# A change to a kernel

A Trainium2 kernel in Tile. Each change is traced through the code before it is run; then its result is given, and at the end why.

## The inputs

From the reference program:

~~~python
D_MODEL = 1024
BATCH = 1
SEQ = 512
DEPTH = 2
GRID_W = 64
CTX_LEN = 256
N_BRANCH = 4
BRANCH_W = D_MODEL // 2
CONV_W = 3
MLSTM_HEADS = 4
MLSTM_HD = BRANCH_W // MLSTM_HEADS
MLSTM_CHUNK = 64
POOL_WINDOWS = (2, 4, 8, 16)
POOL_GW = BRANCH_W // len(POOL_WINDOWS)
ATT_HEAD_DIM = 64
ATT_Q_HEADS = BRANCH_W // ATT_HEAD_DIM
ATT_KV_HEADS = 2
ATT_WINDOW = 128
ATT_BLOCK = 128
ROPE_BASE = 10000.0
SC_W = BRANCH_W
D_FF = 2816
EPS = 1e-6
SPLITS = (BRANCH_W, BRANCH_W, BRANCH_W, BRANCH_W, 4 * MLSTM_HEADS,
          BRANCH_W,
          ATT_Q_HEADS * ATT_HEAD_DIM, ATT_KV_HEADS * ATT_HEAD_DIM, ATT_KV_HEADS * ATT_HEAD_DIM,
          SC_W, SC_W, SC_W,
          N_BRANCH * D_MODEL)
IN_WIDTH = sum(SPLITS)
kernel_name = 'hybrid_mlstm_pool_swa_conv_diffusion_block'
_drawn_inputs = setup_inputs
def setup_inputs(seed: int = 0) -> dict:
    key = jax.random.key(seed)
    ks = jax.random.split(key, 20)
    D = D_MODEL
    nrm = lambda k, shape, s: jax.random.normal(k, shape, jnp.float32) * s
    x = nrm(ks[0], (BATCH, SEQ, D), 1.0)
    c = nrm(ks[1], (BATCH, D), 1.0)
    ctx = nrm(ks[2], (BATCH, CTX_LEN, D), 1.0)
    c_ctx = nrm(ks[3], (D,), 1.0)
    w_mod = nrm(ks[4], (DEPTH, D, 6 * D), 0.5 * D ** -0.5)
    b_mod = nrm(ks[5], (DEPTH, 6 * D), 0.01)
    norm_g = 1.0 + nrm(ks[6], (DEPTH, 4, D), 0.05)
    w_in = nrm(ks[7], (DEPTH, D, IN_WIDTH), D ** -0.5)
    mlstm_qk_conv = nrm(ks[8], (DEPTH, CONV_W, 2 * BRANCH_W), CONV_W ** -0.5)
    in_bias = nrm(ks[9], (DEPTH, 2, MLSTM_HEADS), 0.1)
    f_bias = jnp.linspace(3.0, 6.0, MLSTM_HEADS)[None, None] + nrm(ks[10], (DEPTH, 2, MLSTM_HEADS), 0.1)
    mlstm_gate_bias = jnp.concatenate([in_bias, f_bias], axis=1)
    pool_w = nrm(ks[11], (DEPTH, len(POOL_WINDOWS), POOL_GW, POOL_GW), POOL_GW ** -0.5)
    pool_scale = 1.0 + nrm(ks[12], (DEPTH, BRANCH_W), 0.05)
    attn_sink = nrm(ks[13], (DEPTH, ATT_Q_HEADS), 0.5)
    sconv_w = nrm(ks[14], (DEPTH, CONV_W, SC_W), CONV_W ** -0.5)
    w_branch = nrm(ks[15], (DEPTH, N_BRANCH, BRANCH_W, D), BRANCH_W ** -0.5)
    w_out = nrm(ks[16], (DEPTH, D, D), D ** -0.5)
    ffn_up = nrm(ks[17], (DEPTH, D, 2 * D_FF), D ** -0.5)
    ffn_conv = nrm(ks[18], (DEPTH, CONV_W, 2 * D_FF), CONV_W ** -0.5)
    ffn_down = nrm(ks[19], (DEPTH, D_FF, D), D_FF ** -0.5)
    return {'x': x, 'c': c, 'ctx': ctx, 'c_ctx': c_ctx, 'w_mod': w_mod, 'b_mod': b_mod, 'norm_g': norm_g,
            'w_in': w_in, 'mlstm_qk_conv': mlstm_qk_conv, 'mlstm_gate_bias': mlstm_gate_bias,
            'pool_w': pool_w, 'pool_scale': pool_scale, 'attn_sink': attn_sink, 'sconv_w': sconv_w,
            'w_branch': w_branch, 'w_out': w_out, 'ffn_up': ffn_up, 'ffn_conv': ffn_conv, 'ffn_down': ffn_down}
def setup_inputs(seed=0):
    import zlib
    import numpy as np
    out = dict(_drawn_inputs(seed))
    spreads = {}
    factors = {}
    for name, (base, spread) in spreads.items():
        noise = np.random.default_rng([zlib.crc32(name.encode()), seed]).standard_normal(out[name].shape)
        drawn = base * np.exp(spread * noise) if base else spread * noise
        out[name] = jnp.asarray(drawn.astype(out[name].dtype))
    for name, factor in factors.items():
        out[name] = (out[name] * factor).astype(out[name].dtype)
    return out
~~~

## The kernel

This version passes the check below. Parts that the changes do not touch are left out, as marked.

~~~python
import math
from itertools import cycle
from contextlib import ExitStack
import concourse.bass as bass
import concourse.tile as tile
from concourse import mybir
from concourse.bass import ds, ts
from concourse._compat import with_exitstack
F32 = mybir.dt.float32
F32R = mybir.dt.float32r
AF = mybir.ActivationFunctionType
ALU = mybir.AluOpType
AX = mybir.AxisListType
PSUM = bass.MemoryType.PSUM
P = 128
ARENA = 121 * 256
RATE_GATES = (1, 1.2)
RATE_MOD = 0.25
# ... lines 19 to 29 stand in the diff
TC = 256
T = 768
NT = 6
HM = 4
DFF = 2816
NF = DFF // P
EPS = 1e-6
O_Q, O_K, O_V, O_O, O_G, O_P = 0, 512, 1024, 1536, 2048, 2064
O_AQ, O_AK, O_AV = 2576, 3088, 3216
O_S9, O_S10, O_S11, O_BG = 3344, 3856, 4368, 4880
@with_exitstack
def block_kernel(
    ctx: ExitStack,
    tc: tile.TileContext,
    x,
    c,
    ctx_in,
    c_ctx,
    w_mod,
# ... lines 49 to 59 left out
    ffn_up,
    ffn_conv,
    ffn_down,
# ... lines 63 to 68 left out
):
    nc = tc.nc
    PE, ACT, DVE, POOL = nc.tensor, nc.scalar, nc.vector, nc.gpsimd
    uid = [0]
    def nm(s):
        uid[0] += 1
        return f"{s}_{uid[0]}"
# ... lines 76 to 79 left out
    class Arena:
# ... lines 81 to 84 left out
        def take(self, n, top=False):
            n = (n + 7) // 8 * 8
            if top:
# ... lines 88 to 90 left out
                off = f[0] + f[1]
                self.free = [f for f in self.free if f[1] > 0]
                return off, n
            best = None
            runs, i = [], 0
            while i < len(self.free):
# ... lines 97 to 99 left out
                runs.append((i, k, sum(f[1] for f in self.free[i : k + 1])))
                i = k + 1
            for i0, k0, run in runs:
                for i in range(i0, k0 + 1):
                    size, age = 0, 0
                    for k in range(i, k0 + 1):
                        size += self.free[k][1]
                        age = max(age, self.free[k][2])
                        if size >= n:
                            inside = self.free[i][0] > self.free[i0][0]
                            key = (inside, run > n, run, age)
# ... lines 111 to 116 left out
            off = self.free[i][0]
            end = off + n
            rest = [[max(f[0], end), f[0] + f[1] - max(f[0], end), f[2]] for f in self.free[i : k + 1]]
            self.free[i : k + 1] = [f for f in rest if f[1] > 0]
            return off, n
        def give(self, off, n):
            self.clock += 1
            self.free.append([off, n, self.clock])
            self.free.sort()
    class Pool:
        def __init__(self, top=False):
            self.tags = {}
            self.top = top
        def tile(self, shape, dt, tag, name=None, bufs=1):
            n = math.prod(shape[1:])
            slots = self.tags.setdefault(tag, [])
            if len(slots) < bufs:
                s = arena.take(n, self.top)
            else:
                s = slots.pop(0)
                assert s[1] >= n, tag
            slots.append(s)
            return at(name, shape, dt, arena.base + 4 * s[0])
        def place(self, tag):
            return arena.base + 4 * self.tags[tag][-1][0]
        def release(self, *tags):
            for tg in tags or list(self.tags):
                for s in self.tags.pop(tg):
                    arena.give(*s)
    RAW, WH = 5, 3
    words = 2 * KC * T + (RAW + WH) * 1024 + ARENA
# ... lines 148 to 150 left out
    def at(name, shape, dt, off):
        return nc.alloc_sbuf_tensor_at(nm(name), shape, dt, offset=off).ap()
    UH = at("UH", [P, KC, T], F32R, base)
    UL = at("UL", [P, KC, T], F32R, base + 4 * KC * T)
    ring = base + 8 * KC * T
    arena = Arena(ring + 4096 * (RAW + WH), ARENA)
    slots = {
        "raw": [ring + 4096 * i for i in range(RAW)],
        "wh": [ring + 4096 * (RAW + i) for i in range(WH)],
    }
    def slot(kind):
        s = slots[kind].pop(0)
        slots[kind].append(s)
        return s
    def more_slots(raw):
        for _ in range(raw):
            slots["raw"].append(arena.base + 4 * arena.take(1024)[0])
    class Lent:
        def __init__(self, **counts):
            self.got = []
            for kind, n in counts.items():
# ... lines 172 to 178 stand in the diff
                slots[kind].remove(off)
                arena.give(*piece)
    ps_ = {"mm": 2, "b2": 1, "b1": 2, "pool": tc.alloc_tile_pool(name="psum", bufs=1, space=PSUM)}
    def pst(tag, w):
        return ps_["pool"].tile([P, w], F32, tag=tag, name=nm(tag), bufs=ps_[tag])
    def mm():
        return pst("mm", 1024)
    def b2():
        return pst("b2", 1024)
    def b1():
        return pst("b1", 512)
    def small(tag, n, bufs):
        return perm.tile([P, n], F32, tag=tag, name=nm(tag), bufs=bufs)
    crow = t(perm, [16, P], "crow")
    nc.sync.dma_start(crow[0:8, :], c.rearrange("o (k q) -> (o k) q", q=P))
    nc.scalar.dma_start(crow[8:16, :], c_ctx.rearrange("(k q) -> k q", q=P))
    ident = t(perm, [P, P], "ident")
    nc.scalar.dma_start(ident, k_ident)
    mhalf = t(perm, [P, 1], "mhalf")
    POOL.memset(mhalf, -0.5)
    sel = t(perm, [P, 2, 2], "sel")
    POOL.memset(sel, 0.0)
    POOL.memset(sel[:, 0, 0:1], 1.0)
    POOL.memset(sel[:, 1, 1:2], 1.0)
    selr = t(perm, [P, 2, 2], "selr", F32R)
    ACT.copy(selr, sel)
    lnc = t(perm, [P, 1], "lnc")
    POOL.memset(lnc, -0.5 * math.log(P) - 2.0 * math.log(2.0))
    one = t(perm, [P, 1], "one")
    POOL.memset(one, 1.0)
# ... lines 209 to 212 left out
    cc = t(perm, [P, 2, KC], "cc")
    DVE.tensor_copy(cc.rearrange("p v k -> p (v k)"), cps[:, 0:16])
    cth = t(perm, [P, 2, KC], "cth")
    ACT.activation(cth, cc, AF.Tanh, scale=0.5)
    DVE.scalar_tensor_tensor(cth, cth, 1.0, cc, op0=ALU.add, op1=ALU.mult)
    sc = t(perm, [P, KC, 2], "sc")
# ... lines 219 to 223 left out
    rows_d = [tc.dram_tile([8, 1544], F32, name=f"rows{i}") for i in range(2)]
    def split(raw):
        raw, off = raw
        h = at("wh", [P, 1024], F32R, slot("wh"))
        lo = at("wl", [P, 1024], F32R, off)
        ACT.copy(h, raw)
        POOL.tensor_sub(lo, raw, h.bitcast(F32))
        return h, lo
    def load(src, k):
        off = slot("raw")
        raw = at("raw", [P, 1024], F32, off)
        nc.sync.dma_start(raw.rearrange("p (k c) -> p k c", k=k), src)
        return raw, off
    ahead = {}
    def wcols(l, w, col):
        if (l, col) in ahead and w.tensor.name == w_in.tensor.name:
            return ahead.pop((l, col))
        return split(load(w[:, col : col + P].rearrange("(k p) c -> p k c", p=P), KC))
    def umap(part, q):
        a, b = (0, TX) if part == 0 else (TX, T)
        return [(UL if q else UH)[:, k, a:b] for k in range(KC)]
    def spans(hx, hc, cut=TX):
        return ([(0, c0, c0 + cut) for c0 in range(0, TX, cut)] if hx else []) + ([(1, TX, T)] if hc else [])
    def proj_steps(ps, wh, wl, uh, ul, n, off, sps, stops=(), parts=1):
        passes = []
        for c in range(parts):
            ks = range(c * n // parts, (c + 1) * n // parts)
            passes += [(wh, (uh, ul)[q], i) for i in ks for q in range(2)] + [(wl, uh, i) for i in ks]
        for pi, (w, u, i) in enumerate(passes):
            lw = w[:, off(i) : off(i) + P]
            s, e = pi == 0, pi == 3 * n - 1
            for part, c0, c1 in sps:
                r = u[part][i][:, c0 - TX * part : c1 - TX * part]
# ... lines 257 to 262 left out
    def fm_steps(wts, ps, sps, stops=(), parts=1):
        u = [{sp[0]: umap(sp[0], q) for sp in sps} for q in range(2)]
        return proj_steps(ps, *wts, u[0], u[1], KC, lambda i: i * P, sps, stops, parts)
    def fm(l, w, col, hc, place=mm):
        wts = wcols(l, w, col)
        ps = place()
# ... lines 269 to 271 left out
    def fms(l, w, cols, cut, on, mid):
        wts = [wcols(l, w, col) for col, _ in cols]
        pss = [b2() if i == 2 else mm() for i in range(len(cols))]
        sps = spans(True, any(hc for _, hc in cols), cut)
        n = 0
        for i, sp in enumerate(sps):
# ... lines 278 to 280 left out
            for wt, ps, (col, hc) in zip(wts, pss, cols):
# ... lines 282 to 287 left out
        return pss
# ... lines 289 to 295 left out
        ps = b1()
# ... lines 297 to 313 left out
    halves = (slice(0, D // 2), slice(D // 2, D))
    mods = [perm.tile([P, 6, KC, 2], F32, tag="mod", name=nm("mod"), bufs=2) for _ in range(2)]
    def mod_finish(l, ch, row, md, ks=slice(0, KC)):
        pc = pcs[l][0]
        ps = b1()
        for k in range(KC)[ks]:
# ... lines 320 to 324 left out
        mc = mods[l][:, ch, ks]
        shape = [P, len(range(KC)[ks]), 2]
        DVE.tensor_tensor(
            mc,
            ps[:, 0:16].rearrange("p (k v) -> p k v", v=2)[:, ks],
            pc[:, ch * 8 : ch * 8 + 8][:, ks].unsqueeze(2).to_broadcast(shape),
            op=ALU.add,
        )
        if ch in (1, 4):
            g = pc[:, 48 + (0 if ch == 1 else 16) :][:, 0:8][:, ks]
            DVE.scalar_tensor_tensor(mc, mc, 1.0, g.unsqueeze(2).to_broadcast(shape), op0=ALU.add, op1=ALU.mult)
        elif ch in (2, 5):
            g = pc[:, 48 + (8 if ch == 2 else 24) :][:, 0:8]
            gc = md.tile([P, 2, KC], F32, tag="gc", name=nm("gc"), bufs=1)
            DVE.tensor_tensor(
                gc.rearrange("p v k -> p k v"), mc, g.unsqueeze(2).to_broadcast([P, KC, 2]), op=ALU.mult
# ... lines 341 to 345 left out
            nc.sync.dma_start(gdram[l, ch // 3].rearrange("v (k q) -> (v k) q", q=P), gr)
    def mod_dve(l, ch, md):
        vs = (0, 1) if (l == 0 or ch < 2) else (0,)
        row = []
        for hf in range(2):
            acc = {v: md.tile([P, 512], F32, tag=f"macc{v}", name=nm("macc"), bufs=1) for v in vs}
            for k2 in range(4):
                mr = md.tile([P, 2, 512], F32, tag="mraw", name=nm("mraw"), bufs=2)
                nc.sync.dma_start(
                    mr,
                    w_mod[l, k2 * 256 : (k2 + 1) * 256, ch * D + hf * 512 : ch * D + (hf + 1) * 512].rearrange(
                        "(k p) c -> p k c", p=P
                    ),
                )
                for kk in range(2):
                    k = 2 * k2 + kk
                    for v in vs:
                        if k == 0:
                            DVE.tensor_scalar(acc[v], mr[:, kk], sc[:, k, v : v + 1], None, op0=ALU.mult)
                        else:
                            DVE.scalar_tensor_tensor(
                                acc[v], mr[:, kk], sc[:, k, v : v + 1], acc[v], op0=ALU.mult, op1=ALU.add
                            )
                if k2 == 1:
                    yield
            ps = b1()
            hi = at("mh", [P, 2, 512], F32R, md.place("mraw"))
            for i, v in enumerate(vs):
                lo = at("ml", [P, 512], F32R, md.place(f"macc{v}"))
                ACT.copy(hi[:, v], acc[v])
                POOL.tensor_sub(lo, acc[v], hi[:, v].bitcast(F32))
                for m in (hi[:, v], lo):
                    PE.matmul(
                        ps[0:2, :],
                        lhsT=selr[:, v, :],
                        rhs=m,
                        start=i == 0 and m is not lo,
                        stop=i == len(vs) - 1 and m is lo,
                    )
            r = md.tile([2, 512], F32, tag="mrow", name=nm("mrow"), bufs=2)
            ACT.copy(r, ps[0:2, :])
            row.append(r)
            yield
        mod_finish(l, ch, row, md)
    def mod_load(tag, ch, hf, k2, md):
        mr = md.tile([P, 2, 512], F32, tag=tag, name=nm(tag), bufs=4)
        nc.sync.dma_start(
            mr,
            w_mod[0, k2 * 256 : (k2 + 1) * 256, ch * D + hf * 512 : ch * D + (hf + 1) * 512].rearrange(
# ... lines 395 to 398 left out
    def mod_row(ch, hf, ps, md):
        r = md.tile([2, 512], F32, tag=f"row{ch}", name=nm("mrow"), bufs=2)
        ACT.copy(r, ps[0:2, :])
        mod_finish(0, ch, {hf: r}, md, slice(4 * hf, 4 * hf + 4))
    def mod_first(ch, hf, md):
        acc = [md.tile([P, 512], F32, tag=f"macc{v}", name=nm("macc"), bufs=1) for v in range(2)]
        for k2 in range(4):
            mr = mod_load("mraw", ch, hf, k2, md)
# ... lines 407 to 416 left out
        ps = b1()
        for v in range(2):
            PE.matmul(ps[0:2, :], lhsT=sel[:, v, :], rhs=acc[v], start=v == 0, stop=v == 1)
        mod_row(ch, hf, ps, md)
        yield
    def mod_pe(ch, hf, md):
        ps = b1()
        for k2 in range(4):
            mr = mod_load("praw", ch, hf, k2, md)
            for kk in range(2):
                k = 2 * k2 + kk
                PE.matmul(ps[0:2, :], lhsT=sc[:, k, :], rhs=mr[:, kk], start=k == 0, stop=k == KC - 1)
            yield
        mod_row(ch, hf, ps, md)
    def square(np_, ss, src):
        sq = np_.tile([P, D // 2], F32, tag="sq", name=nm("sq"), bufs=2)
        ACT.activation(sq, src, AF.Square, scale=D**-0.5, accum_out=ss)
    def rstd(s0, s1):
        ms = small("ms", 1, 6)
        POOL.tensor_scalar(ms, s0, s1, EPS, op0=ALU.add, op1=ALU.add)
        r = small("rs", 1, 6)
        POOL.tensor_tensor(r, ms, mhalf, op=ALU.pow)
        return r
    def to_u(np_, l, which, j0, xns, ks=range(KC), inplace=None):
        part = 0 if j0 < 4 else 1
# ... lines 442 to 444 left out
        for k in ks:
# ... lines 446 to 448 left out
            src, uh, ul = ps[:, 0:n], UH[:, k, o : o + n], UL[:, k, o : o + n]
            if inplace is None:
                tt = np_.tile([P, n], F32, tag="tt", name=nm("tt"), bufs=3)
            else:
                tt = inplace[:, j0 : j0 + len(xns), k * P : (k + 1) * P]
                src, uh, ul = (z.rearrange("p (j t) -> p j t", t=P) for z in (src, uh, ul))
            ACT.activation(tt, src, AF.Identity, scale=a[:, k, part : part + 1], bias=b[:, k, part : part + 1])
# ... lines 456 to 458 left out
    def gains(np_, l, which, hc):
        gs = []
        for part in range(2 if hc else 1):
            g = np_.tile([P, D], F32, tag=f"gt{part}", name=nm("gt"), bufs=1)
            nc.sync.dma_start(g, gdram[l, which, part].partition_broadcast(P))
            gs.append(g)
        return gs
    def residual(np_, gs, j, y, src, v, dst, last):
        xr = np_.tile([P, D], F32, tag="xr", name=nm("xr"), bufs=2)
        nc.sync.dma_start(xr, src)
# ... lines 469 to 483 left out
    def dwconv(dst, src, w, hc):
        n = T if hc else TX
        ACT.activation(dst[:, 0:n], src[:, 0:n], AF.Copy, scale=w[1])
        for a, b in ((0, TX),) + (((TX, T),) if hc else ()):
            DVE.scalar_tensor_tensor(
                dst[:, a + 1 : b], src[:, a : b - 1], w[0], dst[:, a + 1 : b], op0=ALU.mult, op1=ALU.add
            )
            DVE.scalar_tensor_tensor(
                dst[:, a : b - 1], src[:, a + 1 : b], w[2], dst[:, a : b - 1], op0=ALU.mult, op1=ALU.add
            )
    def gate_prep(l, gp, cols):
        graw = t(gp, [P, KC, 16], "graw")
        nc.sync.dma_start(graw, w_in[l][:, O_G : O_G + 16].rearrange("(k p) c -> p k c", p=P))
        gh = t(gp, [P, KC, 100], "gh", F32R)
        gl = t(gp, [P, KC, 100], "gl", F32R)
        POOL.memset(gh.bitcast(F32), 0.0)
        POOL.memset(gl.bitcast(F32), 0.0)
        brow = t(gp, [1, 100], "brow")
        POOL.memset(brow, 0.0)
        ones = t(gp, [1, 256], "ones")
        POOL.memset(ones, 1.0)
        for i, q in enumerate((0, 2, 1, 3)):
            s = graw[:, :, 4 * q : 4 * q + 4]
            ACT.copy(gh[:, :, 32 * i : 32 * i + 4], s)
            DVE.tensor_sub(gl[:, :, 32 * i : 32 * i + 4], s, gh[:, :, 32 * i : 32 * i + 4].bitcast(F32))
            nc.sync.dma_start(brow[:, 32 * i : 32 * i + 4], gate_bias[l, q : q + 1, :])
        ps = mm()
        for c0 in range(0, T, 256):
            PE.matmul(ps[0:100, c0 : c0 + 256], lhsT=brow, rhs=ones, start=True, stop=False)
            for pi, (w, u) in enumerate(((gh, UH), (gh, UL), (gl, UH))):
                for k in range(KC):
                    PE.matmul(
# ... lines 516 to 519 left out
                        stop=pi == 2 and k == KC - 1,
# ... lines 521 to 525 left out
        for dst, p0 in ((ig, 0), (lf, 64)):
            POOL.memset(dst, 0.0)
# ... lines 528 to 534 left out
        DVE.scalar_tensor_tensor(lf, lf, 0.0, t1, op0=ALU.min, op1=ALU.subtract)
        m = row("m")
        DVE.tensor_tensor_scan(m, lf, ig, 0.0, op0=ALU.add, op1=ALU.max)
        keep = row("t1")
        POOL.memset(keep, 1.0)
        POOL.memset(keep[:, 0:T:P], 0.0)
        b = row("b")
        DVE.tensor_tensor_scan(b, keep, lf, 0.0, op0=ALU.mult, op1=ALU.add)
# ... lines 543 to 546 left out
        mp = row("mp", NT)
        POOL.memset(mp[:, 0:1], 0.0)
        DVE.tensor_copy(mp[:, 1:NT], m[:, P - 1 : T - 1 : P])
        stg = row("stg", 1544)
        dcy = row("dcy", 8)
        POOL.memset(dcy, 0.0)
        DVE.tensor_tensor(dcy[:, 0:NT], rr[:, P - 1 : T : P], mp, op=ALU.add)
        ACT.activation(stg[:, 1536:1544], dcy, AF.Exp)
        def natural(dst, src, fn):
            fn(dst[0:4, TX:T], src[0:4, 0:TC], lnc[0:4])
            fn(dst[0:4, 0:TX], src[0:4, TC:T], lnc[0:4])
            fn(dst[32:36, 0:T][:, ::-1], src[32:36, 0:T], lnc[32:36])
        POOL.memset(stg[:, 0:1536], 0.0)
# ... lines 560 to 562 left out
        DVE.tensor_tensor(v3(t2), v3(rr), mp.unsqueeze(2).to_broadcast([R, NT, P]), op=ALU.add)
# ... lines 564 to 567 left out
        for i in range(3):
            n_ = row(f"nat{i}")
            POOL.memset(n_, 0.0)
            nat.append(n_)
        natural(nat[0], cs, lambda o, i, b: DVE.tensor_scalar(o, i, b, None, op0=ALU.add))
        t3 = row("lf")
        DVE.tensor_tensor(
            v3(t3), v3(cs), rr[:, P - 1 : T : P].unsqueeze(2).to_broadcast([R, NT, P]), op=ALU.add
# ... lines 576 to 579 left out
        ps = mm()
# ... lines 581 to 596 left out
    def attention(l, ap, pools, kept, ys, pc, sk, mid):
        hc = l == 0
        rope, mask, kh, kl, vv = kept
        def roped(ps, hcx):
            n = T if hcx else TX
            q = ap.tile([P, T], F32, tag="qraw", name=nm("qraw"), bufs=2)
            ACT.copy(q[:, 0:n], ps[:, 0:n])
# ... lines 604 to 612 left out
        for g in range(2):
            s = slice(64 * g, 64 * g + 64)
            o = slice(64 - 64 * g, 128 - 64 * g)
            ACT.copy(kh[g][s, :], k[s, :])
            ACT.copy(kh[g][o, :], k[s, :])
# ... lines 618 to 620 left out
        ACT.copy(v, psv[:, 0:T])
        for j0, n in ((0, 4), (4, 2)):
# ... lines 623 to 625 left out
            src = pv[:, 0 : n * P].rearrange("p (j g c) -> p j g c", g=2, c=64)
            ACT.copy(vv[:, j0 : j0 + n, :, 0:64], src)
            DVE.tensor_sub(vv[:, j0 : j0 + n, :, 64:128], src, vv[:, j0 : j0 + n, :, 0:64].bitcast(F32))
# ... lines 629 to 631 left out
        for jq in range(4):
            q = roped(psq.pop() if psq else fm(l, w_in[l], O_AQ + jq * P, hc), hc)
            n = T if hc else TX
            X = bp.tile([P, 2, T], F32R, tag="X", name=nm("X"), bufs=2)
            for hd in range(2):
                s = slice(64 * hd, 64 * hd + 64)
                o = slice(64 - 64 * hd, 128 - 64 * hd)
                ACT.copy(X[s, hd, 0:n], q[s, 0:n])
# ... lines 640 to 642 left out
            for i in range(6 if hc else 4):
# ... lines 644 to 684 left out
                def finish(i=i, jq=jq, g=g, kts=kts, pt=pt):
# ... lines 686 to 697 left out
                    for k0 in range(0, len(kts), 2):
# ... lines 699 to 710 left out
                        ACT.copy(ph[:, 0:nn], tp[:, 0:nn])
# ... lines 712 to 717 left out
                    lo = bp.tile([64, 256], F32, tag="avl", name=nm("avl"), bufs=1)
                    ACT.copy(lo, av[64:128, 0:256])
                    yr = bp.tile([P, P], F32, tag="yr", name=nm("yr"), bufs=2)
                    for hd in range(2):
                        DVE.tensor_add(
                            yr[64 * hd : 64 * hd + 64, :], av[0:64, hd * P : (hd + 1) * P], lo[:, hd * P : (hd + 1) * P]
                        )
                    part, o = (0, i * P) if i < 4 else (1, (i - 4) * P)
                    yh, yl = ys[part][0][jq], ys[part][1][jq]
                    ACT.copy(yh[:, o : o + P], yr)
# ... lines 728 to 731 left out
    def mlstm_head(l, h, cols, pc, ml, ct, hml):
# ... lines 733 to 735 left out
        def conv_silu(col, f, tag, c):
            w = T if c else TX
            ps = fm(l, w_in[l], col, c)
            cv = ct.tile([P, T], F32, tag="ct", name=nm("cv"), bufs=2)
            dwconv(cv, ps, [pc[:, 80 + 8 * i + f :][:, 0:1] for i in range(3)], c)
            th = ct.tile([P, T], F32, tag="ct", name=nm("th"), bufs=2)
            ACT.activation(th[:, 0:w], cv[:, 0:w], AF.Tanh, scale=0.5)
            o = ml.tile([P, T], F32, tag=tag, name=nm(tag), bufs=1)
            DVE.scalar_tensor_tensor(o[:, 0:w], th[:, 0:w], 1.0, cv[:, 0:w], op0=ALU.add, op1=ALU.mult)
# ... lines 745 to 748 left out
        ps = fm(l, w_in[l], O_V + h * P, True)
        vs = ct.tile([P, T], F32, tag="ct", name=nm("vs"), bufs=2)
        ACT.copy(vs, ps[:, 0:T])
        v1 = ml.tile([P, NT, 130], F32, tag="v1", name=nm("v1"), bufs=1)
        POOL.memset(v1[:, :, 128:129], 1.0)
# ... lines 754 to 771 left out
        for d in range(2):
# ... lines 773 to 778 left out
            POOL.affine_select(
# ... lines 780 to 787 left out
            E.append(e)
# ... lines 789 to 806 left out
        for d in range(2):
# ... lines 808 to 811 left out
            for a in range(2):
# ... lines 813 to 816 left out
                for i, j in enumerate(js):
# ... lines 818 to 830 left out
                    C.append(cn)
            qs = ml.tile([P, T], F32, tag="qs", name=nm("qs"), bufs=1)
            POOL.tensor_mul(qs[:, 0:n], q2[:, 0:n], ib[:, 0:n])
# ... lines 834 to 842 left out
            for a in range(2):
# ... lines 844 to 853 left out
                rb_ = d2.unsqueeze(2).to_broadcast([P, nj, P])
# ... lines 855 to 863 left out
        ps = fm(l, w_in[l], O_O + h * P, hc)
# ... lines 865 to 871 left out
    def new_ys(yp, hc):
        return [
            [[yp.tile([P, w], F32R, tag=f"y{q}{part}", name=nm("ys"), bufs=4) for _ in range(4)] for q in range(2)]
            if (part == 0 or hc)
            else None
            for part, w in ((0, TX), (1, TC))
        ]
    def put_ys(ys, f, src, hc):
        for part, (a, b) in enumerate(((0, TX), (TX, T))):
            if part == 1 and not hc:
                continue
            h, lo = ys[part][0][f], ys[part][1][f]
            ACT.copy(h, src[:, a:b])
            DVE.tensor_sub(lo, src[:, a:b], h.bitcast(F32))
# ... lines 886 to 902 left out
    def merge(l, nb, ys, acc, ct, first, kept):
# ... lines 904 to 907 left out
        for f in range(8):
# ... lines 909 to 914 left out
            if ff == 0:
                bw = split(
                    load(w_branch[l, nb, :, f * P : (f + 2) * P].rearrange("(k p) c -> p k c", p=P), 4)
# ... lines 918 to 920 left out
            if first:
# ... lines 922 to 926 left out
    def sconv_branch(l, ys, pc, ct):
        hc = l == 0
        n = T if hc else TX
        for f in range(4):
            pss = []
            for o in (O_S10, O_S11, O_S9):
                ps = fm(l, w_in[l], o + f * P, hc)
                if o == O_S10:
                    z = ct.tile([P, T], F32, tag="pd", name=nm("z"))
                    ACT.copy(z[:, 0:n], ps[:, 0:n])
                elif o == O_S11:
                    DVE.tensor_mul(z[:, 0:n], ps[:, 0:n], z[:, 0:n])
                    cv = ct.tile([P, T], F32, tag="sa", name=nm("zc"))
                    dwconv(cv, z, [pc[:, 104 + 4 * i + f :][:, 0:1] for i in range(3)], hc)
                else:
                    DVE.tensor_mul(cv[:, 0:n], ps[:, 0:n], cv[:, 0:n])
                    put_ys(ys, f, cv, hc)
                yield
    def pool_branch(l, ys, pc, ct):
# ... lines 946 to 948 left out
        for g in range(4):
            ps = fm(l, w_in[l], O_P + g * P, hc)
            pd = ct.tile([P, WD], F32, tag="pd", name=nm("pd"))
            POOL.memset(pd[:, 0:16], 0.0)
            POOL.memset(pd[:, 528:544], 0.0)
            ACT.copy(pd[:, 16:528], ps[:, 0:TX])
            if hc:
                POOL.memset(pd[:, 800:816], 0.0)
                ACT.copy(pd[:, 544:800], ps[:, TX:T])
# ... lines 958 to 982 left out
            last = ending
            yield
        last()
        yield
    def run(*gens):
        live = [[g, r, 0.0] for g, r in gens]
        while live:
            for g in list(live):
                g[2] += g[1]
                while g[2] >= 1:
                    g[2] -= 1
                    try:
                        next(g[0])
                    except StopIteration:
                        live.remove(g)
                        break
    def seq(*gens):
        for g in gens:
            yield from g
# ... lines 1002 to 1018 stand in the diff
            "21": (UH[:, 4:8, 0:HT], UL[:, 4:8, 0:HT]),
            "22": (UH[:, 4:8, HT:T], UL[:, 4:8, HT:T]),
        }
        blocks = lambda j, k0: Y[:, j, k0 * P : (k0 + 4) * P].rearrange("p (k t) -> p k t", t=P)
        ths, tls, tfs = [], [], []
        for i in range(4):
            ths.append(t(tp, [P, 4, HT], f"th{i}", F32R))
# ... lines 1026 to 1031 stand in the diff
            DVE.tensor_sub(t1, blocks(j + 3, 0), blocks(j, 0))
            DVE.tensor_sub(t2, blocks(j + 3, 4), t1)
            DVE.tensor_sub(t4, blocks(j, 4), t2)
            DVE.tensor_sub(t3, blocks(j + 3, 4), blocks(j + 3, 0))
        for i in (1, 0, 2, 3):
# ... lines 1037 to 1051 stand in the diff
                PE.matmul(
                    ps,
                    lhsT=w[r][:, o + k * P : o + (k + 1) * P],
                    rhs=B[b][q][:, k],
                    start=start and i == 0,
                    stop=stop and i == 11,
                    skip_group_check=True,
# ... lines 1059 to 1083 stand in the diff
                pend.pop()()
            product(a, w1, 512, "21", True, True)
            DVE.tensor_add(gx[:, 0:HT], a, p1)
            product(b, w12, 512, "T2", False, True)
            ACT.copy(u1, b)
            product(c, w12, 0, "T1", True, True)
            product(b, w34, 0, "T3", False, True)
            ACT.copy(u2, b)
            DVE.tensor_add(vx[:, HT:T], c, u2)
            def rest():
                product(b, w22, 0, "T4", False, True)
                ACT.copy(vx[:, 0:HT], b)
                product(c, w34, 512, "22", False, True)
# ... lines 1097 to 1118 stand in the diff
        def down(ps, f, w, a, i):
            for pi, (q, r) in enumerate(((0, 0), (0, 1), (1, 0))):
                for h in halves:
                    PE.matmul(
                        ps[:, h],
                        lhsT=a[q][:, i * P : (i + 1) * P],
                        rhs=w[r][:, h],
                        start=pi == 0 and f == 0,
                        stop=pi == 2 and f == NF - 1,
                    )
        def finish(j, ps):
            v = yb.tile([P, D], F32, tag="y", name=nm("y"), bufs=4)
            residual(np_, gs, j, ps, x1d[j * P : (j + 1) * P, :], v, x2d[j * P : (j + 1) * P, :], False)
            return v
        state = {}
        def sweeps():
            done = []
            u = iter(())
            for s in range(2):
                pss = [mm(), mm(), b2()]
                last = NF - LAST_DOWN if s else NF
                for f in range(last):
                    w, a = factors(s, f)
                    for i in range(3):
                        down(pss[i], f, w, a, i)
                        if f > 3:
                            next(u, None)
                    yield
                if s == 0:
                    done = [finish(j, pss[j]) for j in range(3)]
                    u = to_u(np_, 1, 0, 0, done[0:2])
                else:
                    list(u)
                    fs = [(f, *factors(s, f)) for f in range(last, NF)]
                    for i in range(3):
                        for f, w, a in fs:
                            down(pss[i], f, w, a, i)
                        if i == 2:
                            list(u)
                        done.append(finish(3 + i, pss[i]))
                        if i == 0:
                            u = to_u(np_, 1, 0, 2, done[2:4])
# ... lines 1161 to 1168 stand in the diff
            yield from late
            np_.release()
            yb.release()
        return ending(state["late"])
    def make_rows():
        def rows(wr, w, k, bufs, eng=POOL):
            raw, _ = load(w[k * P : (k + 1) * P, :].unsqueeze(1), 1)
            h = wr.tile([P, 1024], F32R, tag="wrh", name=nm("wrh"), bufs=bufs)
            lo = wr.tile([P, 1024], F32R, tag="wrl", name=nm("wrl"), bufs=bufs)
            ACT.copy(h, raw)
            eng.tensor_sub(lo, raw, h.bitcast(F32))
            return h, lo
        return rows
    def xsrc(l, j):
        if l == 0:
            return x[0, j * P : (j + 1) * P, :] if j < 4 else ctx_in[0, (j - 4) * P : (j - 3) * P, :]
        return x2d[j * P : (j + 1) * P, :]
    n0 = Pool()
    xts = []
    def load_x(j):
        xt = n0.tile([P, D], F32, tag="x0" if j < 4 else "x1", name=nm("x0"), bufs=4)
        xts.append(xt)
        if j < 4:
            nc.sync.dma_start(xt, xsrc(0, j))
    def first(j):
# ... lines 1194 to 1202 left out
    def firsts():
        for j in range(4):
            yield
            load_x(j)
            first(j)
# ... lines 1208 to 1212 left out
    for hf in range(2):
        run((mod_first(1, hf, n0), 1), (mod_pe(0, hf, n0), 1), (firsts() if hf == 0 else iter(()), 1))
        list(to_u(n0, 0, 0, 0, xts[0:4], range(4 * hf, 4 * hf + 4)))
    n0.release(*[tg for tg in n0.tags if tg not in ("x1", "sq", "tt")])
    def late():
# ... lines 1218 to 1220 left out
        for j in (4, 5):
            first(j)
# ... lines 1223 to 1228 left out
    for l in range(2):
        if l == 1:
            more_slots(raw=2)
# ... lines 1232 to 1235 left out
        yp = Pool(l == 0)
        cols = t(yp, [P, 2, 324], "cols")
        ys = new_ys(yp, hc)
        ap = Pool()
        kept = att_prep(l, ap)
        gp = Pool()
# ... lines 1242 to 1249 left out
        bp = Pool()
        pools.append(bp)
        side = [(gates, RATE_GATES[l])]
        if l == 0:
            side.append((seq(*[mod_dve(0, ch, bp) for ch in (2, 4, 3, 5)]), RATE_MOD))
        run((att, 1), *side)
        bp.release()
        ap.release()
        mg = Pool()
        acc = [t(mg, [P, n], f"acc{f}") for f in range(8)]
        for tg in ("pd", "sa", "sb"):
            t(mg, [P, 816], tg)
        hml = [t(mg, [P, n], f"hml{f}") for f in range(4)]
        ml = Pool()
# ... lines 1264 to 1271 left out
        mp = Pool()
        y4 = []
        def heads():
# ... lines 1275 to 1277 left out
            y4.extend(new_ys(mp, hc))
# ... lines 1279 to 1281 left out
        run((heads(), 1), (fills(), 1))
        yp.release()
        mg.release("ct", "pd", "sa", "sb", "pw", *[f"hml{f}" for f in range(4)])
        wr = Pool()
        rows = make_rows()
        fc = conv_params(l)
        ws = []
        for k, _ in enumerate(merge(l, 0, y4, acc, mg, False, True)):
            if k < 6:
                ws.append(rows(wr, w_out[l], k, KC, DVE))
        mg.release("th")
        mp.release()
        ws += [rows(wr, w_out[l], k, KC) for k in range(len(ws), KC)]
        if not hc:
            UH, UL = (at("U1", [P, KC, TX], F32R, base + 4 * KC * TX * i) for i in range(2))
            arena.give(-(RAW + WH) * 1024 - 2 * KC * TC, 2 * KC * TC)
# ... lines 1298 to 1304 left out
        yb = Pool()
# ... lines 1306 to 1310 left out
        np_ = Pool()
        gs = gains(np_, l, 0, hc)
        late = iter(())
        for j in range(njs):
            ps = mm() if j % 3 < 2 else b2()
            for k in range(KC):
                for pi, (m_, q) in enumerate(((UH, 0), (UH, 1), (UL, 0))):
                    for h in halves:
                        PE.matmul(
                            ps[:, h],
                            lhsT=m_[:, k, j * P : (j + 1) * P],
                            rhs=ws[k][q][:, h],
                            start=pi == 0 and k == 0,
                            stop=pi == 2 and k == KC - 1,
# ... lines 1325 to 1330 left out
        wr.release()
        wr = Pool()
        fp = Pool()
        if hc:
            pcs[1] = params(1, nc.sync)
            late = fast_ffn(fc, Y, late, yb, np_, wr, fp)
            continue
        more_slots(raw=4)
        ring = cycle((mm, mm, b2))
        pss = []
        def up_pair(f):
            cv = []
            cols = [q * DFF + f * P for q in range(2)]
            if f == 0:
                cols = [(col, hc) for col in cols + [P]]
                pss.extend(fms(l, ffn_up[l], cols, 256, 3 if hc else 0, late))
                np_.release()
            for q in range(2):
                ps = pss.pop(0) if pss else fm(l, ffn_up[l], cols[q], hc, lambda: next(ring)())
                cvt = fp.tile([P, T], F32, tag="cv", name=nm("fcv"), bufs=3)
                dwconv(cvt, ps, [fc[:, 44 * i + 22 * q + f :][:, 0:1] for i in range(3)], hc)
                cv.append(cvt)
            ACT.activation(cv[0][:, 0:n], cv[0][:, 0:n], AF.Silu)
            DVE.tensor_mul(cv[1][:, 0:n], cv[0][:, 0:n], cv[1][:, 0:n])
            ah = wr.tile([P, n], F32R, tag="ah", name=nm("ah"), bufs=5)
            al = wr.tile([P, n], F32R, tag="al", name=nm("al"), bufs=5)
            ACT.copy(ah, cv[1][:, 0:n])
            DVE.tensor_sub(al, cv[1][:, 0:n], ah.bitcast(F32))
            return ah, al
        def down(av, ws, j, ps, i0, i1, hs=(halves,)):
            for hh in hs:
                for i in range(i0, i1):
                    for pi, (q, r) in enumerate(((0, 0), (0, 1), (1, 0))):
                        for h in hh:
                            PE.matmul(
                                ps[:, h],
                                lhsT=av[i][q][:, j * P : (j + 1) * P],
                                rhs=ws[i][r][:, h],
                                start=pi == 0 and i == 0,
# ... lines 1370 to 1383 stand in the diff
                if hi == NF:
                    break
                for j in range(njs):
                    ps = next(ring)()
                    down(pairs[lo:hi], ws, j, ps, 0, hi - lo)
                    if g == 0:
                        ACT.copy(y[j], ps)
                    else:
                        DVE.tensor_add(y[j], ps, y[j])
                yield
            ffn.last = (pairs[lo:hi], ws)
        run((ffn(), 1))
        fp.release()
        np_ = Pool()
        av, ws = ffn.last
# ... lines 1399 to 1410 stand in the diff
                down(av, ws, j, pss[j], 0, len(av), [halves[0:1], halves[1:2]] if end else [halves])
            if j % 2 == 0:
                list(late)
            for h in halves if end else [slice(0, D)]:
                DVE.tensor_add(y[j][:, h], pss[j][:, h], y[j][:, h])
            residual(np_, gs, j, y[j], x1d[j * P : (j + 1) * P, :], y[j], out[0, j * P : (j + 1) * P, :], True)
        np_.release()
        yb.release()
        wr.release()
    ps_["pool"].release()
    perm.release()
_INS = [
    "x",
    "c",
    "ctx",
    "c_ctx",
    "w_mod",
    "b_mod",
    "norm_g",
# ... lines 1430 to 1438 left out
    "ffn_up",
    "ffn_conv",
    "ffn_down",
# ... lines 1442 to 1470 left out
def kernel(**inputs):
# ... lines 1472 to 1478 left out
    src = [(f"in_{n}_dram", inputs[n]) for n in _INS] + list(_constants().items())
    for name, a in src:
        a = _np.ascontiguousarray(a)
        arrays[name] = a
        args.append(nc.dram_tensor(name, a.shape, _mybir.dt.from_np(a.dtype), kind="ExternalInput").ap())
    for i, (shape, dtype) in enumerate(_OUTS):
        dt = _mybir.dt.from_np(_np.dtype(dtype))
        args.append(nc.dram_tensor(f"out_{i}_dram", shape, dt, kind="ExternalOutput").ap())
# ... lines 1487 to 1491 left out
~~~

## The check

Each version is built for the chip and then run in the instruction-level simulator with its race detector on. The run must end, and the outputs must be finite and agree with the reference within bounds. A version can fail by a data race, a semaphore race, a deadlock, NaN or inf, wrong values, a read of memory that it has not written, or a refusal by the build. The simulator fills memory that was never written with NaN and refuses most reads of bytes that still belong to an earlier tile. Tile gives a tile its slot at its first write; tiles of one tag take their slots in the order in which the code first writes them, while other ready work may be reordered; a deadlock over slots is found when the kernel is built.

## Change 1, to the kernel above

~~~diff
--- before.py
+++ after.py
@@ -19,11 +19,10 @@
 FIRST_GATES = (9, 18)
 GATE_STOPS = (8, 16)
 KV_CUT = (512, 256)
-EDGES = ((0, 3, 6, 9, 12, 15, 17, 22), (0, 4, 8, 12, 15, 18, 22))
-DOWN_ROWS = (5, 4)
-DOWN_AHEAD = (2, 1)
+EDGES = (0, 4, 8, 12, 15, 18, 22)
+DOWN_ROWS = 4
+DOWN_AHEAD = 1
 LAST_DOWN = 4
-RATE_MOD1 = 0.6
 D = 1024
 KC = 8
 TX = 512
@@ -172,7 +171,7 @@
                 for _ in range(n):
                     piece = arena.take(1024)
                     off = arena.base + 4 * piece[0]
-                    slots[kind].append(off)
+                    slots[kind].insert(0, off)
                     self.got.append((kind, off, piece))
         def back(self):
             for kind, off, piece in self.got:
@@ -1002,17 +1001,43 @@
     a_d = tc.dram_tile([NF, P, T], F32, name="a_d")
     HT = T // 2
     def fast_ffn(fc, Y, late, yb, np_, wr, fp):
-        rows = make_rows()
+        mp = Pool()
         def conv_act(f, gps, vps):
-            cg = fp.tile([P, T], F32, tag="cg", name=nm("cg"), bufs=2)
+            cg = fp.tile([P, T], F32, tag="cg", name=nm("cg"), bufs=1)
             dwconv(cg, gps, [fc[:, 44 * i + f :][:, 0:1] for i in range(3)], True)
-            cv = fp.tile([P, T], F32, tag="cv", name=nm("cv"), bufs=3)
+            cv = fp.tile([P, T], F32, tag="cv", name=nm("cv"), bufs=2)
             dwconv(cv, vps, [fc[:, 44 * i + 22 + f :][:, 0:1] for i in range(3)], True)
             ACT.activation(cg, cg, AF.Silu)
             DVE.tensor_mul(cv, cg, cv)
             nc.sync.dma_start(a_d[f], cv)
+        def part(src, off, n=1024):
+            h = at("wh", [P, n], F32R, slot("wh"))
+            lo = at("wl", [P, n], F32R, off)
+            ACT.copy(h, src)
+            POOL.tensor_sub(lo, src, h.bitcast(F32))
+            return h, lo
+        def prepare(f):
+            r1, o1 = load(ffn_up[0][:, f * P : (f + 1) * P].rearrange("(k p) c -> p k c", p=P), KC)
+            r2, o2 = load(ffn_up[0][:, DFF + f * P : DFF + (f + 1) * P].rearrange("(k p) c -> p k c", p=P), KC)
+            os12, os34 = slot("raw"), slot("raw")
+            s12 = at("s12", [P, 1024], F32, os12)
+            s34 = at("s34", [P, 1024], F32, os34)
+            lo, hi = slice(0, 512), slice(512, 1024)
+            DVE.tensor_add(s12[:, lo], r2[:, lo], r2[:, hi])
+            DVE.tensor_sub(s12[:, hi], s12[:, lo], r1[:, lo])
+            DVE.tensor_sub(s34[:, lo], r1[:, lo], r2[:, lo])
+            DVE.tensor_sub(s34[:, hi], r1[:, hi], s12[:, hi])
+            w1 = part(r1, o1)
+            w12 = part(s12, os12)
+            w34 = part(s34, os34)
+            return w1, w12, w34, part(r2[:, hi], o2 + 2048, 512)
+        def outs():
+            return [fp.tile([P, T], F32, tag=tg, name=nm(tg), bufs=2) for tg in ("gx", "vx")]
         pss = fms(0, ffn_up[0], [(0, True), (DFF, True)], 256, 2, late)
         np_.release()
+        first = outs()
+        for o, ps in zip(first, pss):
+            ACT.copy(o, ps[:, 0:T])
         tp = Pool()
         B = {
             "11": (UH[:, 0:4, 0:HT], UL[:, 0:4, 0:HT]),
@@ -1026,6 +1051,8 @@
             tf = t(tp, [P, 4, HT], f"tl{i}")
             tfs.append(tf)
             tls.append(at("tl", [P, 4, HT], F32R, tp.place(f"tl{i}")))
+        lent = [Lent(wh=2)]
+        ready = prepare(1)
         for j in range(3):
             sl = slice(j * P, (j + 1) * P)
             t1, t2, t3, t4 = (tf[:, :, sl] for tf in tfs)
@@ -1037,15 +1064,9 @@
             ACT.copy(ths[i], tfs[i])
             (DVE, POOL)[i % 2].tensor_sub(tls[i], tfs[i], ths[i].bitcast(F32))
             B[f"T{i + 1}"] = (ths[i], tls[i])
-        conv_act(0, *pss)
+        conv_act(0, *first)
         yb.release()
-        lent = Lent(raw=4, wh=4)
-        def part(src, off, n=1024):
-            h = at("wh", [P, n], F32R, slot("wh"))
-            lo = at("wl", [P, n], F32R, off)
-            ACT.copy(h, src)
-            POOL.tensor_sub(lo, src, h.bitcast(F32))
-            return h, lo
+        lent.append(Lent(raw=3, wh=2))
         def product(ps, w, o, b, start, stop):
             passes = [(0, q, k) for k in range(4) for q in range(2)] + [(1, 0, k) for k in range(4)]
             for i, (r, q, k) in enumerate(passes):
@@ -1059,25 +1080,12 @@
                 )
         cs = b2()
         pend = []
-        def pair(f):
-            r1, o1 = load(ffn_up[0][:, f * P : (f + 1) * P].rearrange("(k p) c -> p k c", p=P), KC)
-            r2, o2 = load(ffn_up[0][:, DFF + f * P : DFF + (f + 1) * P].rearrange("(k p) c -> p k c", p=P), KC)
-            os12, os34 = slot("raw"), slot("raw")
-            s12 = at("s12", [P, 1024], F32, os12)
-            s34 = at("s34", [P, 1024], F32, os34)
-            lo, hi = slice(0, 512), slice(512, 1024)
-            DVE.tensor_add(s12[:, lo], r2[:, lo], r2[:, hi])
-            DVE.tensor_sub(s12[:, hi], s12[:, lo], r1[:, lo])
-            DVE.tensor_sub(s34[:, lo], r1[:, lo], r2[:, lo])
-            DVE.tensor_sub(s34[:, hi], r1[:, hi], s12[:, hi])
-            w1 = part(r1, o1)
-            w12 = part(s12, os12)
-            w34 = part(s34, os34)
-            w22 = part(r2[:, hi], o2 + 2048, 512)
+        def pair(f, weights):
+            w1, w12, w34, w22 = weights
             X = mm()
             a, b, c = X[:, 0:HT], X[:, 512 : 512 + HT], cs[:, 512 * (f % 2) :][:, 0:HT]
-            p1, u1, u2 = (fp.tile([P, HT], F32, tag=tg, name=nm(tg), bufs=2) for tg in ("p1", "u1", "u2"))
-            gx, vx = (fp.tile([P, T], F32, tag=tg, name=nm(tg), bufs=2) for tg in ("gx", "vx"))
+            p1, u1, u2 = (fp.tile([P, HT], F32, tag=tg, name=nm(tg), bufs=1) for tg in ("p1", "u1", "u2"))
+            gx, vx = outs()
             product(b, w1, 0, "11", True, True)
             ACT.copy(p1, b)
             if pend:
@@ -1097,22 +1105,25 @@
                 DVE.tensor_add(gx[:, HT:T], c, u1)
                 conv_act(f, gx, vx)
             pend.append(rest)
-        for f in range(1, NF):
-            pair(f)
-        pend.pop()()
-        lent.back()
+        def ups():
+            pair(1, ready)
+            yield
+            for f in range(2, NF):
+                pair(f, prepare(f))
+                yield
+            pend.pop()()
+        run((ups(), 1), (seq(*[mod_dve(1, ch, mp) for ch in (1, 0)]), 0.4))
         tp.release()
         fp.release()
-        mp = Pool()
         np_ = Pool()
         yb = Pool()
         gs = gains(np_, 0, 1, True)
         def factors(s, f):
-            w = rows(wr, ffn_down[0], f, DOWN_ROWS[0])
+            w = split(load(ffn_down[0][f * P : (f + 1) * P, :].unsqueeze(1), 1))
             af = wr.tile([P, HT], F32, tag="af", name=nm("af"), bufs=3)
             nc.sync.dma_start(af, a_d[f, :, s * HT : (s + 1) * HT])
-            ah = wr.tile([P, HT], F32R, tag="ah", name=nm("ah"), bufs=DOWN_ROWS[0])
-            al = wr.tile([P, HT], F32R, tag="al", name=nm("al"), bufs=DOWN_ROWS[0])
+            ah = wr.tile([P, HT], F32R, tag="ah", name=nm("ah"), bufs=5)
+            al = wr.tile([P, HT], F32R, tag="al", name=nm("al"), bufs=5)
             ACT.copy(ah, af)
             DVE.tensor_sub(al, af, ah.bitcast(F32))
             return w, (ah, al)
@@ -1161,8 +1172,10 @@
                         elif i == 2:
                             u = to_u(np_, 1, 0, 4, done[4:6])
                     state["late"] = u
-        run((sweeps(), 1), (seq(*[mod_dve(1, ch, mp) for ch in (1, 0, 2, 4, 3, 5)]), RATE_MOD1))
+        run((sweeps(), 1), (seq(*[mod_dve(1, ch, mp) for ch in (2, 4, 3, 5)]), 0.4))
         mp.release()
+        for x in lent:
+            x.back()
         wr.release()
         np_.release("gt0", "gt1", "xr", "sq")
         def ending(late):
@@ -1370,14 +1383,14 @@
                                 stop=pi == 2 and i == len(av) - 1,
                             )
         def ffn():
-            edges = EDGES[l]
+            edges = EDGES
             pairs = [up_pair(0)]
             for g in range(len(edges) - 1):
                 lo, hi = edges[g], edges[g + 1]
                 while len(pairs) < hi:
                     pairs.append(up_pair(len(pairs)))
                     yield
-                ws = [rows(wr, ffn_down[l], f, DOWN_ROWS[l]) for f in range(lo, hi)]
+                ws = [rows(wr, ffn_down[l], f, DOWN_ROWS) for f in range(lo, hi)]
                 if hi < NF:
                     pairs.append(up_pair(hi))
                     yield
@@ -1399,12 +1412,12 @@
         gs = gains(np_, l, 1, hc)
         late = iter(())
         pss = []
-        for j in range(DOWN_AHEAD[l]):
+        for j in range(DOWN_AHEAD):
             pss.append(next(ring)())
             down(av, ws, j, pss[j], 0, len(av) - 1)
         for j in range(njs):
             end = j == njs - 1
-            if j < DOWN_AHEAD[l]:
+            if j < DOWN_AHEAD:
                 down(av, ws, j, pss[j], len(av) - 1, len(av))
             else:
                 pss.append(next(ring)())
~~~

### Trace

1. The diff, in order.
- Constants: `EDGES`, `DOWN_ROWS` and `DOWN_AHEAD` become scalars or one tuple; `RATE_MOD1` goes.
- `Lent`: pieces now enter `slots[kind]` at the front.
- `fast_ffn` head: `mp` opens early, `cg` 2→1 slots, `cv` 3→2; `part` moves up; the weight half of `pair` becomes `prepare`; `outs()` makes `gx`/`vx`.
- `first` copies the two `mm` PSUM results to SBUF.
- `lent = [Lent(wh=2)]` and `ready = prepare(1)` come before the T sums; then `conv_act(0, *first)`, `yb.release()`, `Lent(raw=3, wh=2)`.
- `pair(f, weights)`: `p1`, `u1`, `u2` have one slot each.
- `ups()` runs beside `mod_dve(1, ch, mp)` for ch 1, 0; lent pieces are kept past the sweeps.
- `factors`: `w` comes from `split(load(...))`, `ah`/`al` 5 slots.
- Sweeps run with ch 2, 4, 3, 5; `x.back()` follows.
- Layer 1 call sites use the scalars.

2. Constants. Layer 0 takes `continue` after `fast_ffn`, so only l = 1 reaches `EDGES`. Old index 1 gave (0,4,8,12,15,18,22), 4 rows, 1 ahead; the new scalars are equal. Groups have 4,4,4,3,3,4 members, at most 4 row slots. No value changes there. The old `[0]` uses in `factors` are replaced, and no printed line still indexes them.

3. Can the rotating wh slots overwrite a live weight? Call the ring w0,w1,w2 in pop order. After `Lent(wh=2)`: [L2,L1,w0,w1,w2]. `prepare(1)` takes L2 (w1), L1 (w12), w0 (w34), w1 (w22), leaving [w2,L2,L1,w0,w1]. The second loan gives [M2,M1,w2,L2,L1,w0,w1], 7 slots. `prepare(2)` takes M2,M1,w2,L2. It is issued before `rest` of pair 1, which still reads `w22` (w1), `w34` (w0). L2 held only pair 1's `w1`, whose last use, `product(a, w1, 512, "21", ...)`, was issued in `pair(1, ready)`. `prepare(3)` takes L1,w0,w1,M2; `rest(1)` was issued in pair 2, and M2 held only pair 2's `w1`. The pattern repeats with period 7, through `prepare(21)`: each new set takes three others and the previous `w1`. Seven is exactly enough.

4. Same for raw. Five slots: `prepare(1)` takes r0..r3, leaving [r4,r0,r1,r2,r3]. Three pieces go in front: [N3,N2,N1,r4,r0..r3]. `prepare(2)` takes the first four, `prepare(3)` takes r0..r3 after `rest(1)` has been issued. Eight slots for two sets hold for every f. With tail insertion `prepare(2)` would have taken r0; here it does not.

5. Does `prepare(1)` clobber the weights of `fms`? It reuses ring bytes those matmuls read, but `fms` has issued all of its matmuls when it returns `pss`, so the new loads are later writers of those addresses and Tile makes the dependency. Between `prepare(1)` and pair 1 nothing calls `slot`: `conv_act` uses `fp`, and `mod_dve` uses `mp` and PSUM.

6. `prepare` internals: `s12` and `s34` read all of `r1`, `r2` before `part(r1, o1)` writes its lo over r1. `part(r2[:, hi], o2 + 2048, 512)` writes bytes 2048..4095 of the slot, exactly `r2[:, hi]`. In-place subtraction has equal element positions. POOL operands are all SBUF.

7. `p1`, `u1`, `u2` with one slot. In pair f, `ACT.copy(p1, b)` precedes `pend.pop()()`. Does `rest(f-1)` read `p1`? It reads `c`, `u1`, `gx`, `vx` and `b`; `p1` was read by `DVE.tensor_add(gx[:, 0:HT], a, p1)` in pair f-1. `u1` is rewritten after the pop, so `rest(f-1)` has had its read issued. `u2` is consumed inside its own pair. Safe.

8. `gx`/`vx`, two slots: `first` takes slot A, pair 1 slot B, pair 2 slot A. `conv_act(0, *first)` was issued before pair 1. Pair 3 takes B; `conv_act(1)` was issued in pair 2. Each half 0:HT and HT:T is written before `conv_act` reads it, so no unwritten bytes. `cg` with one slot and `cv` with two are serial reuse: each reader is already issued when the next tile begins.

9. PSUM. `mm` 2×2 banks, `b2` 2 banks, `b1` 2 banks: 8. `first` copies both `mm` tiles over 0:T, so `X` of pair 1 waits for those copies only. `cs` holds `b2` through the pairs; `mod_dve` uses only `b1`, takes it and empties it between yields. A `b1` tile waits on no `ups` instruction. No cycle. `rest(f-1)` uses the other `cs` bank (`512 * (f % 2)`), and `X` alternates over two slots. In each bank a start=True product comes before the accumulating ones, as the Trainium skill's PSUM page requires.

10. `mod_dve(1, ...)` reads `pcs[1]`, written by `params(1, nc.sync)` before the call. Channels 1 and 0 are what `to_u(np_, 1, 0, ...)` would need; `run` drains both generators before the sweeps, so `mods[1]` is written earlier than before. Channels 2,4,3,5 are also drained before `mp.release()`. The `mh` overlay at `md.place("mraw")` follows the last read of that `mraw` tile.

11. Space, in words of 30976. Early peak: Y about 6144, `tp` 8×1536 = 12288, `first` 1536, loan 2048, `cg`+`cv` 1536: 23552. In the pairs: `tp` 12288, loans 7×1024 = 7168, `fp` 768+1536+1152+3072 = 6528: 25984. `mp`: `mraw` 2048, `macc` 1024, `mrow` 1024: 4096. Sum 30080, or 120320 of 123904 bytes; 3584 bytes remain. The old peak, 12288+9216+8192 = 29696, fits too. The printed lines for channels 1, 0 add no further tile; lines 320 to 324 are left out. A 1024-word tile needs a contiguous run, and the free list at entry depends on left-out lines, so fragmentation cannot be formed; this is the thinnest spot.

12. Sweeps: `wr` 13×384 = 4992, loans 7168; before, `wrh`/`wrl` took 10240 instead of the loans. So 3072 words less. `factors` uses one raw and one wh per f; the tail holds 4 of 8 and 4 of 7, and 4 of 5 `ah`/`al`. The `split` output [P,1024] suits `w[r][:, h]`. `back` removes by address, and every off is still in the list, since `slot` re-appends.

13. Ranking. No ordering, value or unwritten-read fault was found. The riskiest access is `prepare(f+1)` overwriting a wh slot before `rest(f)`, closed by the seven-slot count and the front insertion. A refusal for arena space stays possible through fragmentation with 3584 bytes spare. The forecast is a pass.

Verdict before the run: it passes the check (chance of passing: 84 in 100).

### Result

The version passed the check.

## Why change 1 passed

A near version read memory that it had not written, or went out of bounds:

~~~text
RuntimeError: Attempt to read data for sbuf tensor wh_2333_9526 (id: 1293) accessed memory that's potentially conflicting with
  - wh_2339_9538 (line 151, id: 1299)
~~~

From that version to this one:

~~~diff
--- before.py
+++ after.py
@@ -172,5 +172,5 @@
                     piece = arena.take(1024)
                     off = arena.base + 4 * piece[0]
-                    slots[kind].append(off)
+                    slots[kind].insert(0, off)
                     self.got.append((kind, off, piece))
         def back(self):
@@ -1052,4 +1052,5 @@
             tfs.append(tf)
             tls.append(at("tl", [P, 4, HT], F32R, tp.place(f"tl{i}")))
+        lent = [Lent(wh=2)]
         ready = prepare(1)
         for j in range(3):
@@ -1066,5 +1067,5 @@
         conv_act(0, *first)
         yb.release()
-        lent = Lent(raw=3, wh=4)
+        lent.append(Lent(raw=3, wh=2))
         def product(ps, w, o, b, start, stop):
             passes = [(0, q, k) for k in range(4) for q in range(2)] + [(1, 0, k) for k in range(4)]
@@ -1174,5 +1175,6 @@
         run((sweeps(), 1), (seq(*[mod_dve(1, ch, mp) for ch in (2, 4, 3, 5)]), 0.4))
         mp.release()
-        lent.back()
+        for x in lent:
+            x.back()
         wr.release()
         np_.release("gt0", "gt1", "xr", "sq")
~~~

The tightest place is the hand-rotated `wh` ring. `prepare` calls `part` four times, and `WH` is 3. `lent = [Lent(wh=2)]`, placed before `ready = prepare(1)`, makes five slots, so the four high halves get four different addresses.

The near version made its loan after `prepare(1)`. The fourth `part` (w22) popped the slot of the first (w1). Each `part` draws two names, so w22's `wh` is numbered six above w1's: `wh_2333` and `wh_2339` in the message. `pair(1, ready)` then reads w1 from bytes that w22 has taken. By the simulator's rule, most reads of bytes that belong to a later tile as the earlier one are refused, this one among them; the four-over-three count is the code's.

`insert(0, off)` keeps the next step right. `rest` of pair f is issued after `prepare(f + 1)` and still reads w34 and w22. With three raw and two wh pieces put in front, `prepare(2)` takes M2, M1, w2, L2 and N3, N2, N1, r4, none of which holds those two. With `append`, it would take the wh slot of w34, and raw slot r1, which holds w22's low half (not run separately).

On a chip. No chip run of this version is shown, and a pass in the simulator leaves that open.

The trace in hindsight. The forecast was right. Step 3 decided it, with step 4 for the raw ring: prepare(1) takes four of five slots, and prepare(2) misses the w34 and w22 of pair 1. Step 3 is false in "Seven is exactly enough": the live set is four new slots plus w34 and w22, and since `prepare` takes four in turn, six suffice once rotating. Step 13 leans on that seven-slot count.

Recounted and correct: 30080 words, 120320 bytes, 3584 spare in step 11, and groups 4,4,4,3,3,4 in step 2. The pass settles the doubt of step 11 about fragmentation, which rested on left-out lines.

To carry over. When weight preparation is moved ahead of the point where a hand-rotated ring is enlarged, count the slots one call takes against the ring's size at that moment, then check where the new slots enter relative to slots that a deferred reader still needs.
